# A change to a kernel

A Trainium2 kernel in Tile for eight cores. Each change is traced through the code before it is run; then its result is given, and at the end why.

## The inputs

From the reference program:

~~~python
D_MODEL = 1024
BATCH = 1
SEQ = 1024
DEPTH = 1
D_MIX = D_MODEL
SB_HEADS = 8
SB_HEAD_DIM = 64
D_SB = SB_HEADS * SB_HEAD_DIM
D_RG = D_MIX - D_SB
RG_BLOCKS = 8
RG_BLOCK_DIM = D_RG // RG_BLOCKS
CONV_WIDTH = 4
RG_C = 8.0
D_IN_PROJ = 3 * D_SB + 2 * D_RG
Q_BLOCK = 128
PEER_HEADS = 8
PEER_N_KEYS = 128
PEER_N_EXPERTS = PEER_N_KEYS * PEER_N_KEYS
PEER_D_KEY = 256
PEER_HALF = PEER_D_KEY // 2
PEER_TOPK = 16
TOKEN_CHUNK = 128
EPS = 1e-6
kernel_name = "hymba_stickbreak_rglru_peer"
_drawn_inputs = setup_float32
def setup_float32(seed: int = 0) -> dict:
    key = jax.random.key(0)
    ks = jax.random.split(key, 24)
    f32 = jnp.float32
    def nrm(k, shape, scale):
        return jax.random.normal(k, shape, f32) * scale
    def gain(k, shape):
        return 1.0 + 0.02 * jax.random.normal(k, shape, f32)
    u_a = jax.random.uniform(ks[11], (DEPTH, D_RG), f32, 0.9, 0.999)
    a_base = u_a ** (1.0 / RG_C)
    rg_lambda = jnp.log(a_base) - jnp.log1p(-a_base)
    return {
        "x": jax.random.normal(ks[0], (BATCH, SEQ, D_MODEL), f32),
        "norm_mix": gain(ks[1], (DEPTH, D_MODEL)),
        "w_in": nrm(ks[2], (DEPTH, D_MODEL, D_IN_PROJ), D_MODEL ** -0.5),
        "q_norm": gain(ks[3], (DEPTH, SB_HEAD_DIM)),
        "k_norm": gain(ks[4], (DEPTH, SB_HEAD_DIM)),
        "conv_w": nrm(ks[5], (DEPTH, CONV_WIDTH, D_RG), CONV_WIDTH ** -0.5),
        "conv_b": nrm(ks[6], (DEPTH, D_RG), 0.01),
        "rg_w_a": nrm(ks[7], (DEPTH, RG_BLOCKS, RG_BLOCK_DIM, RG_BLOCK_DIM), RG_BLOCK_DIM ** -0.5),
        "rg_b_a": nrm(ks[8], (DEPTH, D_RG), 0.01),
        "rg_w_x": nrm(ks[9], (DEPTH, RG_BLOCKS, RG_BLOCK_DIM, RG_BLOCK_DIM), RG_BLOCK_DIM ** -0.5),
        "rg_b_x": nrm(ks[10], (DEPTH, D_RG), 0.01),
        "rg_lambda": rg_lambda,
        "out_norm_sb": gain(ks[12], (DEPTH, D_SB)),
        "out_norm_rg": gain(ks[13], (DEPTH, D_RG)),
        "w_out": nrm(ks[14], (DEPTH, D_MIX, D_MODEL), D_MIX ** -0.5),
        "norm_ffn": gain(ks[15], (DEPTH, D_MODEL)),
        "peer_w_query": nrm(ks[16], (DEPTH, D_MODEL, PEER_HEADS, PEER_D_KEY), D_MODEL ** -0.5),
        "peer_sub_keys": nrm(ks[17], (DEPTH, PEER_HEADS, 2, PEER_N_KEYS, PEER_HALF), PEER_HALF ** -0.5),
        "peer_u": nrm(ks[18], (DEPTH, PEER_N_EXPERTS, D_MODEL), D_MODEL ** -0.5),
        "peer_v": nrm(ks[19], (DEPTH, PEER_N_EXPERTS, D_MODEL), PEER_HEADS ** -0.5),
    }
def setup_float32(seed=0):
    import zlib
    import numpy as np
    out = dict(_drawn_inputs(seed))
    spreads = {}
    factors = {'q_norm': 4.887,
     'k_norm': 5.635,
     'rg_b_a': 24.264,
     'rg_b_x': 8.0,
     'out_norm_sb': 10.563,
     'out_norm_rg': 10.247,
     'norm_ffn': 10.064}
    for name, (base, spread) in spreads.items():
        noise = np.random.default_rng([zlib.crc32(name.encode()), seed]).standard_normal(out[name].shape)
        drawn = base * np.exp(spread * noise) if base else spread * noise
        out[name] = __import__('jax').numpy.asarray(drawn.astype(out[name].dtype))
    for name, factor in factors.items():
        out[name] = (out[name] * factor).astype(out[name].dtype)
    return out
def setup_inputs():
    return {k: jnp.asarray(v).astype(jnp.bfloat16) for k, v in setup_float32(0).items()}
~~~

## The kernel

This version passes the check below.

~~~python
import concourse.bass as bass
import concourse.tile as tile
from concourse import mybir
from concourse.kernels.custom_comms import mesh
F32 = mybir.dt.float32
BF = mybir.dt.bfloat16
U32 = mybir.dt.uint32
ALU = mybir.AluOpType
ACT = mybir.ActivationFunctionType
AX = mybir.AxisListType
GROUPS = [list(range(8))]
ALL = ("core_a", "core_b", "hbm")
EPS = 1e-6
NEG = -1.0e9
def dbg(name, ap):
    pass
def input_shard_spec():
    return {
        "conv_w": (None, None, ALL),
        "conv_b": (None, ALL),
        "rg_w_a": (None, ALL, None, None),
        "rg_b_a": (None, ALL),
        "rg_w_x": (None, ALL, None, None),
        "rg_b_x": (None, ALL),
        "rg_lambda": (None, ALL),
        "peer_u": (None, ALL, None),
        "peer_v": (None, ALL, None),
    }
def kernel(tc, ins, outs):
    from contextlib import ExitStack
    with ExitStack() as es:
        _body(es, tc, ins, outs)
def _body(es, tc, ins, outs):
    nc = tc.nc
    V, S, G, T = nc.vector, nc.scalar, nc.gpsimd, nc.tensor
    out = outs[0]
    KB = 1024
    big = es.enter_context(tc.tile_pool(name="big", bufs=1))
    sm = es.enter_context(tc.tile_pool(name="sm", bufs=1))
    ps = es.enter_context(tc.tile_pool(name="ps", bufs=8, space=bass.MemoryType.PSUM))
    dr = es.enter_context(tc.tile_pool(name="dr", bufs=1, space=bass.MemoryType.DRAM))
    def bigt(shape, dt, off, name):
        return big.tile(shape, dt, offset=int(off * KB), name=name)
    def psum(shape=(128, 512), dt=F32):
        return ps.tile(list(shape), dt, name="pt", tag="pt")
    def powr(o, i, p):
        S.activation(out=o, in_=i, func=ACT.Ln)
        S.activation(out=o, in_=o, func=ACT.Exp, scale=p)
    pid = nc.sync.partition_id()
    ENG = mybir.EngineType
    es.enter_context(tc.manual_schedule(engines={ENG.PE, ENG.Activation, ENG.DVE}))
    xT = bigt([128, 8, 1024], BF, 80, "xT")
    UT = bigt([128, 8, 2048], BF, 0, "UT")
    keysT = bigt([128, 16, 128], BF, 198, "keysT")
    wraw = bigt([128, 8, 320], BF, 137, "wraw")
    wsrc = ins["w_in"][0].rearrange("(k p) e -> p k e", p=128)
    def wload(slot, g):
        nc.sync.dma_start(out=wraw[:, :, slot * 64:(slot + 1) * 64],
                          in_=wsrc[:, :, bass.ds(pid * 64 + g * 512, 64)])
    def xload(k):
        nc.sync.dma_start_transpose(out=xT[:, k, :], in_=ins["x"][0][:, k * 128:(k + 1) * 128])
    xload(0)
    xload(1)
    wload(0, 0)
    wload(1, 1)
    for k in range(2, 8):
        xload(k)
    for slot, g in ((3, 4), (4, 3), (2, 2)):
        wload(slot, g)
    gmix = sm.tile([128, 8], BF, name="gmix")
    cols = sm.tile([128, 16], BF, name="cols")
    gout = sm.tile([128, 8], BF, name="gout")
    wgate = sm.tile([128, 2, 64], BF, name="wgate")
    with nc.allow_non_contiguous_dma(reason="small vectors"):
        def c1(src):
            return src.rearrange("(p o) -> p o", o=1)
        q = nc.gpsimd
        q.dma_start(out=gmix[:], in_=ins["norm_mix"][0].rearrange("(k p) -> p k", p=128))
        q.dma_start(out=cols[0:64, 0:1], in_=c1(ins["q_norm"][0]))
        q.dma_start(out=cols[64:128, 0:1], in_=c1(ins["k_norm"][0]))
        for r in (slice(64, 128), slice(0, 64)):
            q.dma_start(out=cols[r, 9:10], in_=c1(ins["rg_lambda"][0]))
            q.dma_start(out=cols[r, 2:6], in_=ins["conv_w"][0].rearrange("j c -> c j"))
            q.dma_start(out=cols[r, 6:7], in_=c1(ins["conv_b"][0]))
            q.dma_start(out=cols[r, 7:8], in_=c1(ins["rg_b_a"][0]))
            q.dma_start(out=cols[r, 8:9], in_=c1(ins["rg_b_x"][0]))
            q.dma_start(out=wgate[r, 0, :], in_=ins["rg_w_a"][0, 0])
            q.dma_start(out=wgate[r, 1, :], in_=ins["rg_w_x"][0, 0])
        q.dma_start(out=gout[0:64, :], in_=ins["out_norm_sb"][0].rearrange("(r p) -> p r", p=64))
        q.dma_start(out=gout[64:128, :], in_=ins["out_norm_rg"][0].rearrange("(r p) -> p r", p=64))
    wo = bigt([128, 8, 1024], BF, 64, "wo")
    nc.sync.dma_start(out=wo[0:64], in_=ins["w_out"][0, 0:512].rearrange("(r p) n -> p r n", p=64))
    nc.sync.dma_start(out=wo[64:128], in_=ins["w_out"][0, 512:1024].rearrange("(r p) n -> p r n", p=64))
    ksrc = ins["peer_sub_keys"][0].rearrange("h p n k -> (h p n) k")
    for c in range(2):
        nc.sync.dma_start_transpose(out=keysT[:, c * 8:(c + 1) * 8, :].rearrange("p a b -> p (a b)"), in_=ksrc[c * 1024:(c + 1) * 1024, :])
    for c in range(2):
        for k in range(8):
            nc.sync.dma_start_transpose(out=UT[:, k, c * 1024:(c + 1) * 1024],
                                        in_=ins["peer_u"][0][c * 1024:(c + 1) * 1024, k * 128:(k + 1) * 128])
    wq = bigt([128, 8, 2048], BF, 32, "wq")
    wqs = ins["peer_w_query"][0].rearrange("(k p) h e -> p k (h e)", p=128)
    for k in range(0, 8, 2):
        nc.sync.dma_start(out=wq[:, k:k + 2, :], in_=wqs[:, k:k + 2, :])
    xown = bigt([128, 1024], BF, 182, "xown")
    gffr = bigt([128, 1024], BF, 184, "gffr")
    ident = sm.tile([128, 128], BF, name="ident")
    ones = sm.tile([128, 128], BF, name="ones")
    tri = sm.tile([128, 128], BF, name="tri")
    cmask = sm.tile([128, 128], BF, name="cmask")
    bones = sm.tile([128, 128], BF, name="bones")
    cst = sm.tile([128, 4], F32, name="cst")
    one1 = sm.tile([1, 1], F32, name="one1")
    V.memset(ones[:], 1.0)
    V.memset(cmask[:], 0.0)
    V.memset(bones[:], 0.0)
    V.memset(bones[0:64, 0:64], 1.0)
    V.memset(bones[64:128, 64:128], 1.0)
    V.memset(cst[:, 0:1], EPS)
    V.memset(cst[:, 1:2], 1.0e-37)
    V.memset(cst[:, 2:3], 1.0)
    V.memset(one1[:], 1.0)
    G.affine_select(out=ident[:], in_=ones[:], pattern=[[-1, 128]], compare_op=ALU.is_equal,
                    fill=0.0, base=0, channel_multiplier=1)
    G.affine_select(out=tri[:], in_=ones[:], pattern=[[-1, 128]], compare_op=ALU.is_gt,
                    fill=0.0, base=0, channel_multiplier=1)
    G.affine_select(out=cmask[:], in_=cmask[:], pattern=[[1, 128]], compare_op=ALU.is_gt,
                    fill=NEG, base=0, channel_multiplier=-1)
    iota_i = bigt([128, 128], mybir.dt.int32, 191, "iota_i")
    iota_b = sm.tile([128, 128], BF, name="iota_b")
    G.iota(iota_i[:], pattern=[[1, 128]], base=0, channel_multiplier=0)
    def b3(t, n):
        return t[:].unsqueeze(2).broadcast_to([128, 8, n])
    PH = [slice(64, 128), slice(0, 64)]
    PG = [slice(0, 64), slice(64, 128)]
    s_z = bigt([128, 9, 512], F32, 96, "s_z")
    lhi = bigt([128, 9, 512], BF, 114, "lhi")
    beta = bigt([128, 9, 512], BF, 123, "beta")
    zero = bigt([128, 512], BF, 137, "zero")
    wqk32 = bigt([128, 8, 128], F32, 142, "wqk32")
    wqkh = bigt([128, 8, 128], BF, 146, "wqkh")
    wqkl = bigt([128, 8, 128], BF, 148, "wqkl")
    wvgx = bigt([128, 8, 256], BF, 150, "wvgx")
    sq = bigt([128, 8, 1024], BF, 154, "sq")
    rt = bigt([128, 512], F32, 154, "rt")
    at = bigt([128, 512], F32, 156, "at")
    tt = bigt([128, 512], F32, 158, "tt")
    vv = bigt([128, 512], F32, 160, "vv")
    it = bigt([128, 512], BF, 162, "it")
    iy = bigt([128, 512], BF, 163, "iy")
    gu = bigt([128, 512], F32, 164, "gu")
    gxb = [bigt([128, 4 + 512], BF, 166 + 1.25 * h, f"gxb{h}") for h in range(2)]
    yb = bigt([128, 512], BF, 168.5, "yb")
    erow = bigt([128, 1024], F32, 170, "erow")
    rrow = bigt([128, 1024], F32, 174, "rrow")
    qkn = bigt([128, 1024], F32, 178, "qkn")
    rqk = bigt([128, 1024], F32, 182, "rqk")
    sqb = bigt([128, 1024], BF, 186, "sqb")
    vt = bigt([128, 8, 64], BF, 188, "vt")
    ex = bigt([128, 8, 128], BF, 189, "ex")
    exf = ex[:].rearrange("p a b -> p (a b)")
    q2 = bigt([128, 1024], BF, 192, "q2")
    k2 = bigt([128, 1024], BF, 194, "k2")
    klo = bigt([64, 1024], BF, 196, "klo")
    gmixf = sm.tile([128, 8], F32, name="gmixf")
    colsf = sm.tile([128, 16], F32, name="colsf")
    goutf = sm.tile([128, 8], F32, name="goutf")
    rcol = sm.tile([128, 8], F32, name="rcol")
    dg = sm.tile([128, 4, 64], BF, name="dg")
    spl = sm.tile([128, 4], F32, name="spl")
    H = [slice(0, 512), slice(512, 1024)]
    S.preload_act_table_set("natural_log_exp_and_others")
    V.tensor_copy(out=gmixf[:], in_=gmix[:])
    V.tensor_tensor(out=wqk32[:], in0=wraw[:, :, 0:128], in1=b3(gmixf, 128), op=ALU.mult)
    for k in range(2):
        S.activation(out=sq[:, k, :], in_=xT[:, k, :], func=ACT.Square)
    S.copy(out=wqkh[:, 0:4], in_=wqk32[:, 0:4])
    V.tensor_copy(out=wqkh[:, 4:8], in_=wqk32[:, 4:8])
    V.tensor_tensor(out=wqkl[:], in0=wqk32[:], in1=wqkh[:], op=ALU.subtract)
    pqk = [psum(), psum()]
    for k in range(8):
        if k >= 2:
            if k < 6:
                S.activation(out=sq[:, k, :], in_=xT[:, k, :], func=ACT.Square)
            else:
                V.tensor_tensor(out=sq[:, k, :], in0=xT[:, k, :], in1=xT[:, k, :], op=ALU.mult)
        if k in (3, 5, 7):
            V.tensor_tensor(out=sq[:, k - 1, :], in0=sq[:, k - 1, :], in1=sq[:, k, :], op=ALU.add)
        if k == 2:
            V.tensor_tensor(out=sq[:, 0, :], in0=sq[:, 0, :], in1=sq[:, 1, :], op=ALU.add)
        if k in (3, 5, 7):
            V.tensor_tensor(out=sq[:, 0, :], in0=sq[:, 0, :], in1=sq[:, k - 1, :], op=ALU.add)
        for h in (1, 0):
            T.matmul(pqk[h][:], wqkh[:, k, :], xT[:, k, H[h]], start=k == 0, stop=False)
            T.matmul(pqk[h][:], wqkl[:, k, :], xT[:, k, H[h]], start=False, stop=k == 7)
    pss = [psum(), psum()]
    for h in (1, 0):
        T.matmul(pss[h][:], ones[:], sq[:, 0, H[h]], start=True, stop=True)
    V.tensor_copy(out=colsf[:, 0:1], in_=cols[:, 0:1])
    V.tensor_scalar(out=colsf[0:64, 0:1], in0=colsf[0:64, 0:1], scalar1=0.125, scalar2=None, op0=ALU.mult)
    for h in (1, 0):
        S.activation(out=sqb[:, H[h]], in_=pqk[h][:], func=ACT.Square)
    for h in (1, 0):
        V.tensor_scalar(out=erow[:, H[h]], in0=pss[h][:], scalar1=EPS / 1024, scalar2=EPS * EPS, op0=ALU.mult, op1=ALU.add)
    pq = [psum(), psum()]
    for h in (1, 0):
        T.matmul(pq[h][:], bones[:], sqb[:, H[h]], start=True, stop=True)
    V.tensor_tensor(out=wvgx[:, :, 64:192], in0=wraw[:, :, 192:320], in1=b3(gmixf, 128), op=ALU.mult)
    for h in (1, 0):
        V.scalar_tensor_tensor(out=rqk[:, H[h]], in0=pq[h][:], scalar=1.0 / 64, in1=erow[:, H[h]], op0=ALU.mult, op1=ALU.add)
        powr(rqk[:, H[h]], rqk[:, H[h]], -0.5)
    V.tensor_copy(out=wvgx[:, :, 192:256], in_=wvgx[:, :, 64:128])
    V.tensor_tensor(out=wvgx[:, :, 0:64], in0=wraw[:, :, 128:192], in1=b3(gmixf, 64), op=ALU.mult)
    def rroww(h):
        S.activation(out=rrow[:, H[h]], in_=pss[h][:], func=ACT.Ln, scale=1.0 / 1024, bias=cst[:, 0:1])
        S.activation(out=rrow[:, H[h]], in_=rrow[:, H[h]], func=ACT.Exp, scale=-0.5)
    rroww(0)
    pgx = [psum(), psum()]
    for h in range(2):
        for k in range(8):
            T.matmul(pgx[h][:], wvgx[:, k, 64 + 64 * h:192 + 64 * h], xT[:, k, H[h]], start=k == 0, stop=k == 7)
    for h in (1, 0):
        V.scalar_tensor_tensor(out=qkn[:, H[h]], in0=pqk[h][:], scalar=colsf[:, 0:1], in1=rqk[:, H[h]], op0=ALU.mult, op1=ALU.mult)
        S.copy(out=q2[0:64, H[h]], in_=qkn[0:64, H[h]])
        S.copy(out=k2[0:64, H[h]], in_=qkn[64:128, H[h]])
        V.tensor_copy(out=k2[64:128, H[h]], in_=qkn[64:128, H[h]])
        V.tensor_tensor(out=klo[:, H[h]], in0=qkn[64:128, H[h]], in1=k2[64:128, H[h]], op=ALU.subtract)
        V.tensor_tensor(out=q2[64:128, H[h]], in0=qkn[0:64, H[h]], in1=q2[0:64, H[h]], op=ALU.subtract)
        if h:
            rroww(1)
    V.tensor_copy(out=colsf[:, 2:10], in_=cols[:, 2:10])
    V.tensor_scalar(out=spl[:, 0:1], in0=colsf[:, 9:10], scalar1=-1.0, scalar2=None, op0=ALU.mult)
    V.tensor_tensor(out=spl[:, 1:2], in0=spl[:, 0:1], in1=colsf[:, 9:10], op=ALU.min)
    S.activation(out=spl[:, 1:2], in_=spl[:, 1:2], func=ACT.Exp)
    S.activation(out=spl[:, 1:2], in_=spl[:, 1:2], func=ACT.Ln, bias=cst[:, 2:3])
    for j in range(4):
        for h in range(2):
            V.tensor_scalar(out=dg[PH[h], j, :], in0=ident[PH[h], PH[h]], scalar1=colsf[PH[h], 2 + j:3 + j], scalar2=None, op0=ALU.mult)
    V.memset(gxb[0][:, 0:4], 0.0)
    for h in range(2):
        V.tensor_tensor(out=gxb[h][:, 4:516], in0=pgx[h][:], in1=rrow[:, H[h]], op=ALU.mult)
    V.tensor_copy(out=gxb[1][0:64, 0:4], in_=gxb[0][64:128, 512:516])
    vps = []
    for h in range(2):
        vps.append(psum([128, 4, 64]))
        for a in range(4):
            for k in range(8):
                T.matmul(vps[h][:, a, :], xT[:, k, (4 * h + a) * 128:(4 * h + a + 1) * 128], wvgx[:, k, 0:64], start=k == 0, stop=k == 7)
    prc = psum([128, 8])
    for a in range(8):
        T.matmul(prc[:, a:a + 1], rrow[0:1, a * 128:(a + 1) * 128], one1[:], start=True, stop=True)
    V.tensor_copy(out=rcol[:], in_=prc[:])
    for h in range(2):
        V.tensor_tensor(out=vt[:, 4 * h:4 * h + 4, :], in0=vps[h][:], in1=rcol[:, 4 * h:4 * h + 4].unsqueeze(2).broadcast_to([128, 4, 64]), op=ALU.mult)
    blk = []
    off = 0
    for h in (1, 0):
        for j in reversed(range(4 * h + 4)):
            q0 = max(j * 128, h * 512)
            n = (h + 1) * 512 - q0
            blk.append((h, j, q0, n, off))
            off += n
    s_f = s_z[:].rearrange("p a b -> p (a b)")
    l_f = lhi[:].rearrange("p a b -> p (a b)")
    b_f = beta[:].rearrange("p a b -> p (a b)")
    po = {}
    rgp = {}
    for b, (h, j, q0, n, o) in enumerate(blk):
        pt = psum()
        diag = j * 128 >= h * 512
        T.matmul(pt[:, 0:n], k2[:, j * 128:(j + 1) * 128], q2[:, q0:q0 + n], start=True, stop=False)
        T.matmul(pt[:, 0:n], klo[:, j * 128:(j + 1) * 128], q2[0:64, q0:q0 + n], start=False, stop=not diag)
        if diag:
            T.matmul(pt[:, 0:128], ident[:], cmask[:], start=False, stop=True)
        S.activation(out=s_f[:, o:o + n], in_=pt[:, 0:n], func=ACT.Sigmoid, scale=-1.0)
        G.tensor_scalar(out=b_f[:, o:o + n], in0=s_f[:, o:o + n], scalar1=-1.0, scalar2=1.0, op0=ALU.mult, op1=ALU.add)
        if b == 3:
            rgp[0] = psum()
            for r in range(2):
                for jj in range(4):
                    T.matmul(rgp[0][PH[r]], dg[PH[r], jj, :], gxb[r][PH[r], 1 + jj:1 + jj + 512], start=jj == 0, stop=jj == 3)
            V.tensor_scalar(out=yb[:], in0=rgp[0][:], scalar1=colsf[:, 6:7], scalar2=None, op0=ALU.add)
            for r in range(2):
                V.tensor_tensor(out=gu[PG[r]], in0=gxb[r][PG[r], 4:516], in1=gxb[r][PG[r], 4:516], op=ALU.mult)
            V.tensor_scalar(out=gu[:], in0=gu[:], scalar1=2 * 0.7978845608028654 * 0.044715, scalar2=2 * 0.7978845608028654,
                            op0=ALU.mult, op1=ALU.add)
            for r in range(2):
                V.tensor_tensor(out=gu[PG[r]], in0=gu[PG[r]], in1=gxb[r][PG[r], 4:516], op=ALU.mult)
            V.tensor_scalar(out=spl[:, 0:1], in0=spl[:, 0:1], scalar1=0.0, scalar2=spl[:, 1:2], op0=ALU.max, op1=ALU.add)
            V.tensor_scalar(out=spl[:, 2:3], in0=spl[:, 0:1], scalar1=8.0, scalar2=None, op0=ALU.mult)
            V.tensor_scalar(out=spl[:, 3:4], in0=spl[:, 0:1], scalar1=-8.0, scalar2=None, op0=ALU.mult)
        if b == 7:
            for i, dst in ((0, rt), (1, it)):
                pt = psum()
                for r in range(2):
                    T.matmul(pt[PH[r]], wgate[PH[r], i, :], yb[PH[r]], start=True, stop=True)
                S.activation(out=dst[:], in_=pt[:], func=ACT.Sigmoid, bias=colsf[:, 7 + i:8 + i])
    S.activation(out=tt[:], in_=rt[:], func=ACT.Tanh, scale=spl[:, 2:3])
    V.tensor_tensor(out=iy[:], in0=it[:], in1=yb[:], op=ALU.mult)
    S.activation(out=gu[:], in_=gu[:], func=ACT.Sigmoid)
    S.preload_act_table_set("natural_log_exp_and_others")
    gf = rt
    V.tensor_copy(out=goutf[:], in_=gout[:])
    V.memset(zero[:], 0.0)
    lsum = {}
    state = {}
    def ln_blk(b):
        h, j, q0, n, o = blk[b]
        S.activation(out=l_f[:, o:o + n], in_=s_f[:, o:o + n], func=ACT.Ln, bias=cst[:, 1:2])
    def mm_blk(b):
        h, j, q0, n, o = blk[b]
        top = j == 4 * h + 3
        pt = psum()
        T.matmul(pt[:, 0:n], tri[:], l_f[:, o:o + n], start=True, stop=top)
        if not top:
            prev, pn = lsum[h]
            T.matmul(pt[:, n - pn:n], ones[:], prev, start=False, stop=True)
        state[b] = pt
        if top:
            lsum[h] = (l_f[:, o:o + n], n)
        elif j > 0:
            prev, pn = lsum[h]
            t = bigt([128, 512], BF, 134 + (b % 3), f"ls{b}")
            V.tensor_tensor(out=t[:, n - pn:n], in0=l_f[:, o + n - pn:o + n], in1=prev, op=ALU.add)
            if pn < n:
                V.tensor_copy(out=t[:, 0:n - pn], in_=l_f[:, o:o + n - pn])
            lsum[h] = (t[:, 0:n], n)
    def ex_blk(b):
        h, j, q0, n, o = blk[b]
        pt = state[b]
        et = bigt([128, 512], BF, 132 + (b % 2), f"et{b}")
        S.activation(out=et[:, 0:n], in_=pt[:, 0:n], func=ACT.Exp)
        V.tensor_tensor(out=b_f[:, o:o + n], in0=b_f[:, o:o + n], in1=et[:, 0:n], op=ALU.mult)
    def av_blk(b):
        h, j, q0, n, o = blk[b]
        if j == 4 * h + 3:
            po[h] = psum([64, 512])
            T.matmul(po[h][:], vt[:, 0, :], zero[:], start=True, stop=False)
        T.matmul(po[h][:, 512 - n:512], vt[:, j, :], b_f[:, o:o + n], start=False, stop=j == 0)
        if j == 0:
            V.tensor_copy(out=exf[0:64, H[h]], in_=po[h][:])
    NB = len(blk)
    ln_blk(0)
    ln_blk(1)
    for b in range(NB + 1):
        if b + 2 < NB:
            ln_blk(b + 2)
        if b < NB:
            mm_blk(b)
        if b == 0:
            S.activation(out=at[:], in_=rt[:], func=ACT.Exp, scale=spl[:, 3:4])
            V.tensor_tensor(out=vv[:], in0=at[:], in1=at[:], op=ALU.mult)
            V.scalar_tensor_tensor(out=vv[:], in0=vv[:], scalar=1.0, in1=tt[:], op0=ALU.add, op1=ALU.mult)
            V.tensor_scalar(out=vv[:], in0=vv[:], scalar1=1.0e-19, scalar2=None, op0=ALU.max)
            for r in range(2):
                G.tensor_tensor(out=gf[PH[r]], in0=gu[PG[r]], in1=gxb[r][PG[r], 4:516], op=ALU.mult)
        if b < NB:
            ex_blk(b)
        if b >= 1:
            av_blk(b - 1)
        if b == 3:
            powr(vv[:], vv[:], 0.5)
            V.tensor_tensor(out=vv[:], in0=iy[:], in1=vv[:], op=ALU.mult)
            V.tensor_tensor_scan(out=tt[PH[0]], data0=at[PH[0]], data1=vv[PH[0]], initial=0.0, op0=ALU.mult, op1=ALU.add)
            V.tensor_copy(out=spl[0:64, 1:2], in_=tt[64:128, 511:512])
        if b == 5:
            V.tensor_tensor_scan(out=tt[PH[1]], data0=at[PH[1]], data1=vv[PH[1]], initial=spl[0:64, 1:2], op0=ALU.mult, op1=ALU.add)
        if b == 7:
            V.tensor_tensor(out=exf[64:128, 0:512], in0=tt[PH[0]], in1=gf[PH[0]], op=ALU.mult)
            V.tensor_tensor(out=exf[64:128, 512:1024], in0=tt[PH[1]], in1=gf[PH[1]], op=ALU.mult)
    dbg("ex", ex[:])
    for r in range(8):
        G.tensor_scalar(out=wo[:, r, :], in0=wo[:, r, :], scalar1=goutf[:, r:r + 1], scalar2=None, op0=ALU.mult)
    nc.sync.dma_start(out=xown[:], in_=ins["x"][0, bass.ds(pid * 128, 128), :])
    nc.sync.dma_start(out=gffr[:], in_=ins["norm_ffn"][0].partition_broadcast(128))
    mx = bigt([128, 8, 128], BF, 192, "mx")
    V.tensor_copy(out=mx[:, 0, 0:8], in_=UT[:, :, 2047])
    V.tensor_copy(out=iota_b[:], in_=iota_i[:])
    mesh.tile_mesh_alltoall_device(tc, mx[:], ex[:], replica_groups=GROUPS, stream="a")
    osq = bigt([128, 8, 128], BF, 194, "osq")
    V.tensor_tensor(out=osq[:], in0=mx[:], in1=mx[:], op=ALU.mult)
    pn = psum([128, 128])
    for r in range(8):
        T.matmul(pn[:], bones[:], osq[:, r, :], start=r == 0, stop=r == 7)
    rb = bigt([128, 128], F32, 168, "rb")
    S.activation(out=rb[:], in_=pn[:], func=ACT.Ln, scale=1.0 / 512, bias=cst[:, 0:1])
    S.activation(out=rb[:], in_=rb[:], func=ACT.Exp, scale=-0.5)
    for c in range(4):
        V.tensor_tensor(out=mx[:, 2 * c:2 * c + 2, :], in0=mx[:, 2 * c:2 * c + 2, :],
                        in1=rb[:].unsqueeze(1).broadcast_to([128, 2, 128]), op=ALU.mult)
    x1 = bigt([128, 1024], F32, 176, "x1")
    hn = bigt([128, 1024], BF, 180, "hn")
    st = sm.tile([128, 4], F32, name="st")
    jk = bigt([128, 512], F32, 170, "jk")
    for h in range(2):
        pt = psum()
        for r in range(8):
            T.matmul(pt[:], mx[:, r, :], wo[:, r, H[h]], start=r == 0, stop=r == 7)
        V.tensor_tensor(out=x1[:, H[h]], in0=pt[:], in1=xown[:, H[h]], op=ALU.add)
        S.activation(out=jk[:], in_=x1[:, H[h]], func=ACT.Square, accum_out=st[:, h:h + 1])
        if h == 0:
            V.tensor_scalar(out=st[:, 2:3], in0=st[:, 0:1], scalar1=1.0 / 1024, scalar2=EPS, op0=ALU.mult, op1=ALU.add)
    dbg("x1", x1[:])
    S.activation(out=st[:, 3:4], in_=st[:, 1:2], func=ACT.Ln, scale=1.0 / 1024, bias=st[:, 2:3])
    S.activation(out=st[:, 3:4], in_=st[:, 3:4], func=ACT.Exp, scale=-0.5)
    hT = bigt([128, 8, 128], BF, 196, "hT")
    for h in range(2):
        V.scalar_tensor_tensor(out=hn[:, H[h]], in0=x1[:, H[h]], scalar=st[:, 3:4], in1=gffr[:, H[h]], op0=ALU.mult, op1=ALU.mult)
        pt = psum([128, 4, 128], BF)
        for k in range(4):
            kk = h * 4 + k
            T.transpose(pt[:, k, :], hn[:, kk * 128:(kk + 1) * 128], ident[:])
        S.copy(out=hT[:, h * 4:h * 4 + 4, :], in_=pt[:])
    x1r = bigt([128, 8, 128], F32, 186, "x1r")
    for m in range(8):
        nc.sync.dma_start(out=x1r[:, m, :], in_=x1[m * 16:(m + 1) * 16, :].rearrange("p (f n) -> p f n", f=8))
    hA = bigt([128, 8, 8, 128], BF, 144, "hA")
    mesh.tile_mesh_allgather_device(tc, hA[:].rearrange("p r k t -> p r (k t)"), hT[:].rearrange("p k t -> p (k t)"),
                                    "R p f -> S p R f", replica_groups=GROUPS, stream="b")
    Vt = bigt([128, 16, 1024], BF, 80, "Vt")
    vsrc = ins["peer_v"][0].rearrange("(i j) d -> j i d", j=128)
    for i in range(0, 16, 4):
        nc.sync.dma_start(out=Vt[:, i:i + 4, :], in_=vsrc[:, i:i + 4, :])
    qT = bigt([128, 16, 128], BF, 190, "qT")
    for c in range(4):
        pt = psum([128, 4, 128])
        for b in range(4):
            hp = c * 4 + b
            for k in range(8):
                T.matmul(pt[:, b, :], wq[:, k, hp * 128:(hp + 1) * 128], hT[:, k, :], start=k == 0, stop=k == 7)
        S.copy(out=qT[:, c * 4:c * 4 + 4, :], in_=pt[:])
    s_sb = bigt([128, 16, 128], F32, 160, "s_sb")
    for c in range(4):
        pt = psum([128, 4, 128])
        for b in range(4):
            hp = c * 4 + b
            T.matmul(pt[:, b, :], qT[:, hp, :], keysT[:, hp, :], start=True, stop=True)
        S.copy(out=s_sb[:, c * 4:c * 4 + 4, :], in_=pt[:])
    dbg("s", s_sb[:])
    top = bigt([128, 16, 16], F32, 168, "top")
    idx = bigt([128, 16, 16], U32, 169, "idx")
    idx_e = bigt([128, 16, 16, 16], BF, 40, "idx_e")
    iota_e = bigt([128, 128, 16], BF, 48, "iota_e")
    cand = bigt([128, 8, 80], F32, 170, "cand")
    best = bigt([128, 8, 16], F32, 172.5, "best")
    pos = bigt([128, 8, 16], U32, 173, "pos")
    ge = bigt([128, 8, 16], F32, 173.5, "ge")
    gb = bigt([128, 128], BF, 174, "gb")
    dec = bigt([128, 2, 8, 16], U32, 60, "dec")
    decb = bigt([128, 2, 8, 16], BF, 61, "decb")
    dt = bigt([128, 3, 8, 16], BF, 61.5, "dt")
    ab = bigt([128, 8, 2, 16], BF, 62.25, "ab")
    ij = bigt([128, 2, 8, 16], BF, 62.75, "ij")
    eq = bigt([128, 16, 16, 16], BF, 32, "eq")
    ijg = bigt([128, 3, 128], BF, 190, "ijg")
    gz = sm.tile([128, 8], F32, name="gz")
    A = bigt([128, 8, 16, 8, 16], BF, 112, "A")
    G.tensor_copy(out=iota_e[:], in_=iota_b[:].unsqueeze(2).broadcast_to([128, 128, 16]))
    def top16(n, src, val, ind, rest):
        for g in range(0, n, 2):
            pr = [(g + i, rest[i]) for i in range(2)]
            for i, _ in pr:
                V.max(out=val[:, i, 0:8], in_=src[:, i, :])
            for i, _ in pr:
                V.max_index(out=ind[:, i, 0:8], in_max=val[:, i, 0:8], in_values=src[:, i, :])
            for i, o in pr:
                V.match_replace(out=o[:], in_to_replace=val[:, i, 0:8], in_values=src[:, i, :], imm_value=-3.0e38)
            for i, o in pr:
                V.max(out=val[:, i, 8:16], in_=o[:])
            for i, o in pr:
                V.max_index(out=ind[:, i, 8:16], in_max=val[:, i, 8:16], in_values=o[:])
    def topk():
        top16(16, s_sb, top, idx, [bigt([128, 128], F32, 174.5 + 0.5 * i, f"s2_{i}") for i in range(2)])
        G.tensor_copy(out=idx_e[:], in_=idx[:].unsqueeze(3).broadcast_to([128, 16, 16, 16]))
        topv = top[:].rearrange("p (h two) k -> p h two k", two=2)
        V.tensor_tensor(out=cand[:, :, 0:16], in0=topv[:, :, 1, :], in1=topv[:, :, 0, 0:1].broadcast_to([128, 8, 16]), op=ALU.add)
        V.tensor_tensor(out=cand[:, :, 16:24], in0=topv[:, :, 0, 8:16], in1=topv[:, :, 1, 0:1].broadcast_to([128, 8, 8]), op=ALU.add)
        V.tensor_tensor(out=cand[:, :, 24:80].rearrange("p h (a b) -> p h a b", b=8),
                        in0=topv[:, :, 0, 1:8].unsqueeze(3).broadcast_to([128, 8, 7, 8]),
                        in1=topv[:, :, 1, 0:8].unsqueeze(2).broadcast_to([128, 8, 7, 8]), op=ALU.add)
        top16(8, cand, best, pos, [bigt([128, 80], F32, 174.5 + 0.5 * i, f"c2_{i}") for i in range(2)])
    def lookup():
        V.tensor_tensor(out=ge[:], in0=best[:], in1=best[:, :, 0:1].broadcast_to([128, 8, 16]), op=ALU.subtract)
        S.activation(out=ge[:], in_=ge[:], func=ACT.Exp)
        V.tensor_scalar(out=dec[:, 0], in0=pos[:], scalar1=3, scalar2=None, op0=ALU.logical_shift_right)
        V.tensor_scalar(out=dec[:, 1], in0=pos[:], scalar1=7, scalar2=None, op0=ALU.bitwise_and)
        V.tensor_copy(out=decb[:], in_=dec[:])
        V.tensor_scalar(out=dt[:, 0], in0=decb[:, 0], scalar1=2.0, scalar2=8.0, op0=ALU.is_equal, op1=ALU.mult)
        V.tensor_scalar(out=dt[:, 1], in0=decb[:, 0], scalar1=1.0, scalar2=8.0, op0=ALU.is_equal, op1=ALU.mult)
        V.scalar_tensor_tensor(out=dt[:, 2], in0=dt[:, 0], scalar=0.125, in1=decb[:, 1], op0=ALU.mult, op1=ALU.mult)
        V.tensor_tensor(out=dt[:, 1], in0=dt[:, 1], in1=decb[:, 1], op=ALU.add)
        V.tensor_tensor(out=ab[:, :, 1, :], in0=dt[:, 1], in1=dt[:, 2], op=ALU.subtract)
        V.tensor_scalar(out=decb[:, 0], in0=decb[:, 0], scalar1=-2.0, scalar2=0.0, op0=ALU.add, op1=ALU.max)
        V.tensor_tensor(out=dt[:, 0], in0=dt[:, 0], in1=decb[:, 0], op=ALU.add)
        V.tensor_tensor(out=ab[:, :, 0, :], in0=dt[:, 0], in1=dt[:, 2], op=ALU.add)
        abv = ab[:].rearrange("p h x k -> p (h x) k")
        V.tensor_tensor(out=eq[:], in0=iota_e[:, 0:16, :].unsqueeze(1).broadcast_to([128, 16, 16, 16]),
                        in1=abv.unsqueeze(2).broadcast_to([128, 16, 16, 16]), op=ALU.is_equal)
        V.tensor_tensor(out=eq[:], in0=eq[:], in1=idx_e[:], op=ALU.mult)
        for w in (8, 4, 2):
            V.tensor_tensor(out=eq[:, :, 0:w, :], in0=eq[:, :, 0:w, :], in1=eq[:, :, w:2 * w, :], op=ALU.add)
        eqx = eq[:].rearrange("p (h x) c k -> p x h c k", x=2)
        for x in range(2):
            V.tensor_tensor(out=ij[:, x], in0=eqx[:, x, :, 0, :], in1=eqx[:, x, :, 1, :], op=ALU.add)
        V.tensor_reduce(out=gz[:], in_=ge[:], axis=AX.X, op=ALU.add)
        V.reciprocal(out=gz[:], in_=gz[:])
        V.tensor_tensor(out=gb[:].rearrange("p (h k) -> p h k", h=8), in0=ge[:], in1=gz[:].unsqueeze(2).broadcast_to([128, 8, 16]), op=ALU.mult)
        dbg("ij", ij[:])
        dbg("ge", gb[:])
    def ijg_t():
        pt = psum([128, 3, 128], BF)
        T.transpose(pt[:, 0, :], ij[:, 0].rearrange("p h k -> p (h k)"), ident[:])
        T.transpose(pt[:, 1, :], ij[:, 1].rearrange("p h k -> p (h k)"), ident[:])
        T.transpose(pt[:, 2, :], gb[:], ident[:])
        V.tensor_copy(out=ijg[:], in_=pt[:])
    oh = {}
    def onehot(c):
        ohj = bigt([128, 128, 16], BF, 32 + 8 * (c % 2), f"ohj{c}")
        ohi = bigt([128, 128, 16], BF, 36 + 8 * (c % 2), f"ohi{c}")
        ts = slice(c * 16, (c + 1) * 16)
        def row(x):
            return ijg[:, x, ts].unsqueeze(1).broadcast_to([128, 128, 16])
        V.tensor_tensor(out=ohj[:], in0=iota_e[:], in1=row(1), op=ALU.is_equal)
        V.tensor_tensor(out=ohi[:], in0=iota_e[:], in1=row(0), op=ALU.is_equal)
        V.tensor_tensor(out=ohi[:], in0=ohi[:], in1=row(2), op=ALU.mult)
        oh[c] = (ohj, ohi)
    wsb = {}
    wrb = {}
    def wmat(c):
        m = c // 2
        if c % 2 == 0:
            wsb[m] = bigt([128, 8, 16, 32], BF, (52, 160)[m % 2], f"ws{m}")
            wrb[m] = bigt([128, 8, 16, 32], BF, 64 + 8 * (m % 2), f"wr{m}")
        ohj, ohi = oh[c]
        for t4 in range(4):
            pt = psum([128, 4, 128])
            for t_ in range(4):
                tl = t4 * 4 + t_
                T.matmul(pt[:, t_, :], ohj[:, :, tl], ohi[:, :, tl], start=True, stop=True)
            o = (c % 2) * 16 + t4 * 4
            S.copy(out=wsb[m][:, :, :, o:o + 4].rearrange("p s i t -> p t (s i)"), in_=pt[:])
    def wexch(m):
        mesh.tile_mesh_alltoall_device(tc, wrb[m][:].rearrange("p s i t -> p s (i t)"), wsb[m][:].rearrange("p s i t -> p s (i t)"),
                                       replica_groups=GROUPS, stream="a")
    def hmul(mu):
        m, u = mu // 2, mu % 2
        V.tensor_tensor(out=A[:, mu], in0=A[:, mu],
                        in1=wrb[m][:, :, :, u * 16:(u + 1) * 16].rearrange("p r i t -> p i r t"), op=ALU.mult)
    def ugroup(g):
        half, i = g // 16, g % 16
        pt = psum([128, 4, 128])
        for k in range(8):
            T.matmul(pt[:], UT[:, k, i * 128:(i + 1) * 128], hA[:, half * 4:half * 4 + 4, k, :], start=k == 0, stop=k == 7)
        S.activation(out=A[:, :, i, half * 4:half * 4 + 4, :].rearrange("p m r t -> p r m t"),
                     in_=pt[:].rearrange("p r (m t) -> p r m t", m=8), func=ACT.Gelu_apprx_tanh)
    def vmm(mu):
        pts = [psum(), psum()]
        for i in range(16):
            lt = A[:, mu, i].rearrange("p r t -> p (r t)")
            for h in range(2):
                T.matmul(pts[h][:], lt, Vt[:, i, h * 512:(h + 1) * 512], start=i == 0, stop=i == 15)
        return pts
    def vred(mu, pts):
        y = bigt([128, 1024], BF, 182 + 2 * (mu % 2), f"y{mu}")
        V.tensor_copy(out=y[:, 0:512], in_=pts[0][:])
        S.copy(out=y[:, 512:1024], in_=pts[1][:])
        red = sm.tile([128, 128], BF, name="red", tag="red", bufs=2)
        mesh.tile_mesh_reducescatter_device(tc, red[:], y[:], "R (S p) (f n) -> S (p f) n", sizes={"f": 8, "p": 16},
                                            replica_groups=GROUPS)
        return red
    def vout(mu, red):
        fin = sm.tile([128, 128], BF, name="fin", tag="fin", bufs=2)
        V.tensor_tensor(out=fin[:], in0=red[:], in1=x1r[:, mu, :], op=ALU.add)
        gat = dr.tile([8, 128, 128], BF, name=f"gat{mu}")
        mesh.tile_mesh_allgather_device(tc, gat[:, :, :], fin[:], "R q n -> S R q n", replica_groups=GROUPS, stream="c")
        nc.sync.dma_start(out=out[0].rearrange("(r m p) d -> m r (p d)", r=8, m=8)[mu],
                          in_=gat[:, :, :].rearrange("r q n -> r (q n)"))
    def wstep(c):
        wmat(c)
        if c % 2:
            wexch(c // 2)
    topk()
    for g in range(14):
        ugroup(g)
    lookup()
    for g in range(14, 20):
        ugroup(g)
    ijg_t()
    onehot(0)
    onehot(1)
    for g in range(20, 23):
        ugroup(g)
    g = 23
    for c in range(5):
        wstep(c)
        if c + 2 < 6:
            onehot(c + 2)
        n = (2, 2, 2, 2, 1)[c]
        for _ in range(n):
            ugroup(g)
            g += 1
    reds = {}
    hmul(0)
    hmul(1)
    for mu in range(8):
        if mu == 0:
            wstep(5)
            onehot(6)
            onehot(7)
        if mu == 1:
            wstep(6)
            wstep(7)
        if mu + 2 < 8:
            hmul(mu + 2)
        pts = vmm(mu)
        if mu:
            vout(mu - 1, reds[mu - 1])
        reds[mu] = vred(mu, pts)
    vout(7, reds[7])
~~~

## The check

Each version is built for the chip and then run in the instruction-level simulator with its race detector on. The run must end, and the outputs must be finite and agree with the reference within bounds. A version can fail by a data race, a semaphore race, a deadlock, NaN or inf, wrong values, a read of memory that it has not written, or a refusal by the build. The simulator fills memory that was never written with NaN and refuses most reads of bytes that still belong to an earlier tile. Tile gives a tile its slot at its first write; tiles of one tag take their slots in the order in which the code first writes them, while other ready work may be reordered; a deadlock over slots is found when the kernel is built.

## Change 1, to the kernel above

~~~diff
--- before.py
+++ after.py
@@ -47,47 +47,24 @@
         S.activation(out=o, in_=i, func=ACT.Ln)
         S.activation(out=o, in_=o, func=ACT.Exp, scale=p)
     pid = nc.sync.partition_id()
+    pids = nc.scalar.partition_id()
     ENG = mybir.EngineType
     es.enter_context(tc.manual_schedule(engines={ENG.PE, ENG.Activation, ENG.DVE}))
     xT = bigt([128, 8, 1024], BF, 80, "xT")
     UT = bigt([128, 8, 2048], BF, 0, "UT")
     keysT = bigt([128, 16, 128], BF, 198, "keysT")
-    wraw = bigt([128, 8, 320], BF, 137, "wraw")
+    wraw = bigt([128, 8, 320], BF, 136, "wraw")
     wsrc = ins["w_in"][0].rearrange("(k p) e -> p k e", p=128)
-    def wload(slot, g):
-        nc.sync.dma_start(out=wraw[:, :, slot * 64:(slot + 1) * 64],
-                          in_=wsrc[:, :, bass.ds(pid * 64 + g * 512, 64)])
+    def wload(q, p, slot, g):
+        q.dma_start(out=wraw[:, :, slot * 64:(slot + 1) * 64], in_=wsrc[:, :, bass.ds(p * 64 + g * 512, 64)])
     def xload(k):
         nc.sync.dma_start_transpose(out=xT[:, k, :], in_=ins["x"][0][:, k * 128:(k + 1) * 128])
-    xload(0)
-    xload(1)
-    wload(0, 0)
-    wload(1, 1)
-    for k in range(2, 8):
+    wload(nc.scalar, pids, 0, 0)
+    wload(nc.scalar, pids, 1, 1)
+    for k in range(8):
         xload(k)
     for slot, g in ((3, 4), (4, 3), (2, 2)):
-        wload(slot, g)
-    gmix = sm.tile([128, 8], BF, name="gmix")
-    cols = sm.tile([128, 16], BF, name="cols")
-    gout = sm.tile([128, 8], BF, name="gout")
-    wgate = sm.tile([128, 2, 64], BF, name="wgate")
-    with nc.allow_non_contiguous_dma(reason="small vectors"):
-        def c1(src):
-            return src.rearrange("(p o) -> p o", o=1)
-        q = nc.gpsimd
-        q.dma_start(out=gmix[:], in_=ins["norm_mix"][0].rearrange("(k p) -> p k", p=128))
-        q.dma_start(out=cols[0:64, 0:1], in_=c1(ins["q_norm"][0]))
-        q.dma_start(out=cols[64:128, 0:1], in_=c1(ins["k_norm"][0]))
-        for r in (slice(64, 128), slice(0, 64)):
-            q.dma_start(out=cols[r, 9:10], in_=c1(ins["rg_lambda"][0]))
-            q.dma_start(out=cols[r, 2:6], in_=ins["conv_w"][0].rearrange("j c -> c j"))
-            q.dma_start(out=cols[r, 6:7], in_=c1(ins["conv_b"][0]))
-            q.dma_start(out=cols[r, 7:8], in_=c1(ins["rg_b_a"][0]))
-            q.dma_start(out=cols[r, 8:9], in_=c1(ins["rg_b_x"][0]))
-            q.dma_start(out=wgate[r, 0, :], in_=ins["rg_w_a"][0, 0])
-            q.dma_start(out=wgate[r, 1, :], in_=ins["rg_w_x"][0, 0])
-        q.dma_start(out=gout[0:64, :], in_=ins["out_norm_sb"][0].rearrange("(r p) -> p r", p=64))
-        q.dma_start(out=gout[64:128, :], in_=ins["out_norm_rg"][0].rearrange("(r p) -> p r", p=64))
+        wload(nc.sync, pid, slot, g)
     wo = bigt([128, 8, 1024], BF, 64, "wo")
     nc.sync.dma_start(out=wo[0:64], in_=ins["w_out"][0, 0:512].rearrange("(r p) n -> p r n", p=64))
     nc.sync.dma_start(out=wo[64:128], in_=ins["w_out"][0, 512:1024].rearrange("(r p) n -> p r n", p=64))
@@ -104,8 +81,25 @@
         nc.sync.dma_start(out=wq[:, k:k + 2, :], in_=wqs[:, k:k + 2, :])
     xown = bigt([128, 1024], BF, 182, "xown")
     gffr = bigt([128, 1024], BF, 184, "gffr")
+    gmix = sm.tile([128, 8], BF, name="gmix")
+    cols = sm.tile([128, 16], BF, name="cols")
+    gout = sm.tile([128, 8], BF, name="gout")
+    wgate = sm.tile([128, 2, 64], BF, name="wgate")
+    with nc.allow_non_contiguous_dma(reason="small vectors"):
+        def c1(src):
+            return src.rearrange("(p o) -> p o", o=1)
+        q = nc.gpsimd
+        q.dma_start(out=gmix[:], in_=ins["norm_mix"][0].rearrange("(k p) -> p k", p=128))
+        q.dma_start(out=cols[0:64, 0:1], in_=c1(ins["q_norm"][0]))
+        q.dma_start(out=cols[64:128, 0:1], in_=c1(ins["k_norm"][0]))
     ident = sm.tile([128, 128], BF, name="ident")
     ones = sm.tile([128, 128], BF, name="ones")
+    wrm = bigt([128, 512], BF, 141, "wrm")
+    V.memset(wrm[:], 0.0)
+    def warm(n):
+        pt = psum()
+        for _ in range(n):
+            T.matmul(pt[:], wrm[:, 0:128], wrm[:], start=True, stop=True)
     tri = sm.tile([128, 128], BF, name="tri")
     cmask = sm.tile([128, 128], BF, name="cmask")
     bones = sm.tile([128, 128], BF, name="bones")
@@ -129,6 +123,17 @@
     iota_i = bigt([128, 128], mybir.dt.int32, 191, "iota_i")
     iota_b = sm.tile([128, 128], BF, name="iota_b")
     G.iota(iota_i[:], pattern=[[1, 128]], base=0, channel_multiplier=0)
+    with nc.allow_non_contiguous_dma(reason="small vectors"):
+        for r in (slice(64, 128), slice(0, 64)):
+            q.dma_start(out=cols[r, 9:10], in_=c1(ins["rg_lambda"][0]))
+            q.dma_start(out=cols[r, 2:6], in_=ins["conv_w"][0].rearrange("j c -> c j"))
+            q.dma_start(out=cols[r, 6:7], in_=c1(ins["conv_b"][0]))
+            q.dma_start(out=cols[r, 7:8], in_=c1(ins["rg_b_a"][0]))
+            q.dma_start(out=cols[r, 8:9], in_=c1(ins["rg_b_x"][0]))
+            q.dma_start(out=wgate[r, 0, :], in_=ins["rg_w_a"][0, 0])
+            q.dma_start(out=wgate[r, 1, :], in_=ins["rg_w_x"][0, 0])
+        q.dma_start(out=gout[0:64, :], in_=ins["out_norm_sb"][0].rearrange("(r p) -> p r", p=64))
+        q.dma_start(out=gout[64:128, :], in_=ins["out_norm_rg"][0].rearrange("(r p) -> p r", p=64))
     def b3(t, n):
         return t[:].unsqueeze(2).broadcast_to([128, 8, n])
     PH = [slice(64, 128), slice(0, 64)]
@@ -136,7 +141,6 @@
     s_z = bigt([128, 9, 512], F32, 96, "s_z")
     lhi = bigt([128, 9, 512], BF, 114, "lhi")
     beta = bigt([128, 9, 512], BF, 123, "beta")
-    zero = bigt([128, 512], BF, 137, "zero")
     wqk32 = bigt([128, 8, 128], F32, 142, "wqk32")
     wqkh = bigt([128, 8, 128], BF, 146, "wqkh")
     wqkl = bigt([128, 8, 128], BF, 148, "wqkl")
@@ -178,6 +182,8 @@
     V.tensor_copy(out=wqkh[:, 4:8], in_=wqk32[:, 4:8])
     V.tensor_tensor(out=wqkl[:], in0=wqk32[:], in1=wqkh[:], op=ALU.subtract)
     pqk = [psum(), psum()]
+    warm(8)
+    pss = [psum(), psum()]
     for k in range(8):
         if k >= 2:
             if k < 6:
@@ -193,9 +199,9 @@
         for h in (1, 0):
             T.matmul(pqk[h][:], wqkh[:, k, :], xT[:, k, H[h]], start=k == 0, stop=False)
             T.matmul(pqk[h][:], wqkl[:, k, :], xT[:, k, H[h]], start=False, stop=k == 7)
-    pss = [psum(), psum()]
     for h in (1, 0):
         T.matmul(pss[h][:], ones[:], sq[:, 0, H[h]], start=True, stop=True)
+    V.tensor_tensor(out=wvgx[:, :, 64:192], in0=wraw[:, :, 192:320], in1=b3(gmixf, 128), op=ALU.mult)
     V.tensor_copy(out=colsf[:, 0:1], in_=cols[:, 0:1])
     V.tensor_scalar(out=colsf[0:64, 0:1], in0=colsf[0:64, 0:1], scalar1=0.125, scalar2=None, op0=ALU.mult)
     for h in (1, 0):
@@ -205,7 +211,6 @@
     pq = [psum(), psum()]
     for h in (1, 0):
         T.matmul(pq[h][:], bones[:], sqb[:, H[h]], start=True, stop=True)
-    V.tensor_tensor(out=wvgx[:, :, 64:192], in0=wraw[:, :, 192:320], in1=b3(gmixf, 128), op=ALU.mult)
     for h in (1, 0):
         V.scalar_tensor_tensor(out=rqk[:, H[h]], in0=pq[h][:], scalar=1.0 / 64, in1=erow[:, H[h]], op0=ALU.mult, op1=ALU.add)
         powr(rqk[:, H[h]], rqk[:, H[h]], -0.5)
@@ -246,6 +251,7 @@
         for a in range(4):
             for k in range(8):
                 T.matmul(vps[h][:, a, :], xT[:, k, (4 * h + a) * 128:(4 * h + a + 1) * 128], wvgx[:, k, 0:64], start=k == 0, stop=k == 7)
+    warm(4)
     prc = psum([128, 8])
     for a in range(8):
         T.matmul(prc[:, a:a + 1], rrow[0:1, a * 128:(a + 1) * 128], one1[:], start=True, stop=True)
@@ -301,30 +307,33 @@
     S.preload_act_table_set("natural_log_exp_and_others")
     gf = rt
     V.tensor_copy(out=goutf[:], in_=gout[:])
-    V.memset(zero[:], 0.0)
+    for r in range(8):
+        V.tensor_scalar(out=wo[:, r, :], in0=wo[:, r, :], scalar1=goutf[:, r:r + 1], scalar2=None, op0=ALU.mult)
     lsum = {}
     state = {}
     def ln_blk(b):
         h, j, q0, n, o = blk[b]
         S.activation(out=l_f[:, o:o + n], in_=s_f[:, o:o + n], func=ACT.Ln, bias=cst[:, 1:2])
+    def ls_blk(b):
+        h, j, q0, n, o = blk[b]
+        if j == 4 * h + 3:
+            lsum[b] = (l_f[:, o:o + n], n)
+        elif j > 0:
+            prev, pn = lsum[b - 1]
+            t = bigt([128, 512], BF, 134 + (b % 7), f"ls{b}")
+            V.tensor_tensor(out=t[:, n - pn:n], in0=l_f[:, o + n - pn:o + n], in1=prev, op=ALU.add)
+            if pn < n:
+                V.tensor_copy(out=t[:, 0:n - pn], in_=l_f[:, o:o + n - pn])
+            lsum[b] = (t[:, 0:n], n)
     def mm_blk(b):
         h, j, q0, n, o = blk[b]
         top = j == 4 * h + 3
         pt = psum()
         T.matmul(pt[:, 0:n], tri[:], l_f[:, o:o + n], start=True, stop=top)
         if not top:
-            prev, pn = lsum[h]
+            prev, pn = lsum[b - 1]
             T.matmul(pt[:, n - pn:n], ones[:], prev, start=False, stop=True)
         state[b] = pt
-        if top:
-            lsum[h] = (l_f[:, o:o + n], n)
-        elif j > 0:
-            prev, pn = lsum[h]
-            t = bigt([128, 512], BF, 134 + (b % 3), f"ls{b}")
-            V.tensor_tensor(out=t[:, n - pn:n], in0=l_f[:, o + n - pn:o + n], in1=prev, op=ALU.add)
-            if pn < n:
-                V.tensor_copy(out=t[:, 0:n - pn], in_=l_f[:, o:o + n - pn])
-            lsum[h] = (t[:, 0:n], n)
     def ex_blk(b):
         h, j, q0, n, o = blk[b]
         pt = state[b]
@@ -335,18 +344,21 @@
         h, j, q0, n, o = blk[b]
         if j == 4 * h + 3:
             po[h] = psum([64, 512])
-            T.matmul(po[h][:], vt[:, 0, :], zero[:], start=True, stop=False)
+            T.matmul(po[h][:], vt[:, 0, :], wrm[:], start=True, stop=False)
         T.matmul(po[h][:, 512 - n:512], vt[:, j, :], b_f[:, o:o + n], start=False, stop=j == 0)
         if j == 0:
             V.tensor_copy(out=exf[0:64, H[h]], in_=po[h][:])
     NB = len(blk)
-    ln_blk(0)
-    ln_blk(1)
-    for b in range(NB + 1):
-        if b + 2 < NB:
-            ln_blk(b + 2)
-        if b < NB:
-            mm_blk(b)
+    for b in range(3):
+        ln_blk(b)
+        ls_blk(b)
+    mm_blk(0)
+    for b in range(NB + 2):
+        if b + 3 < NB:
+            ln_blk(b + 3)
+            ls_blk(b + 3)
+        if b + 1 < NB:
+            mm_blk(b + 1)
         if b == 0:
             S.activation(out=at[:], in_=rt[:], func=ACT.Exp, scale=spl[:, 3:4])
             V.tensor_tensor(out=vv[:], in0=at[:], in1=at[:], op=ALU.mult)
@@ -356,8 +368,8 @@
                 G.tensor_tensor(out=gf[PH[r]], in0=gu[PG[r]], in1=gxb[r][PG[r], 4:516], op=ALU.mult)
         if b < NB:
             ex_blk(b)
-        if b >= 1:
-            av_blk(b - 1)
+        if b >= 2:
+            av_blk(b - 2)
         if b == 3:
             powr(vv[:], vv[:], 0.5)
             V.tensor_tensor(out=vv[:], in0=iy[:], in1=vv[:], op=ALU.mult)
@@ -369,8 +381,6 @@
             V.tensor_tensor(out=exf[64:128, 0:512], in0=tt[PH[0]], in1=gf[PH[0]], op=ALU.mult)
             V.tensor_tensor(out=exf[64:128, 512:1024], in0=tt[PH[1]], in1=gf[PH[1]], op=ALU.mult)
     dbg("ex", ex[:])
-    for r in range(8):
-        G.tensor_scalar(out=wo[:, r, :], in0=wo[:, r, :], scalar1=goutf[:, r:r + 1], scalar2=None, op0=ALU.mult)
     nc.sync.dma_start(out=xown[:], in_=ins["x"][0, bass.ds(pid * 128, 128), :])
     nc.sync.dma_start(out=gffr[:], in_=ins["norm_ffn"][0].partition_broadcast(128))
     mx = bigt([128, 8, 128], BF, 192, "mx")
@@ -378,10 +388,12 @@
     V.tensor_copy(out=iota_b[:], in_=iota_i[:])
     mesh.tile_mesh_alltoall_device(tc, mx[:], ex[:], replica_groups=GROUPS, stream="a")
     osq = bigt([128, 8, 128], BF, 194, "osq")
+    warm(8)
     V.tensor_tensor(out=osq[:], in0=mx[:], in1=mx[:], op=ALU.mult)
     pn = psum([128, 128])
     for r in range(8):
         T.matmul(pn[:], bones[:], osq[:, r, :], start=r == 0, stop=r == 7)
+    warm(6)
     rb = bigt([128, 128], F32, 168, "rb")
     S.activation(out=rb[:], in_=pn[:], func=ACT.Ln, scale=1.0 / 512, bias=cst[:, 0:1])
     S.activation(out=rb[:], in_=rb[:], func=ACT.Exp, scale=-0.5)
@@ -580,35 +592,30 @@
         if c % 2:
             wexch(c // 2)
     topk()
-    for g in range(14):
+    for g in range(11):
         ugroup(g)
     lookup()
-    for g in range(14, 20):
+    for g in range(11, 17):
         ugroup(g)
     ijg_t()
     onehot(0)
     onehot(1)
-    for g in range(20, 23):
+    for g in range(17, 20):
         ugroup(g)
-    g = 23
-    for c in range(5):
+    g = 20
+    for c in range(7):
         wstep(c)
-        if c + 2 < 6:
+        if c + 2 < 8:
             onehot(c + 2)
-        n = (2, 2, 2, 2, 1)[c]
-        for _ in range(n):
-            ugroup(g)
-            g += 1
+        for _ in range(2):
+            if g < 32:
+                ugroup(g)
+                g += 1
     reds = {}
     hmul(0)
     hmul(1)
     for mu in range(8):
-        if mu == 0:
-            wstep(5)
-            onehot(6)
-            onehot(7)
         if mu == 1:
-            wstep(6)
             wstep(7)
         if mu + 2 < 8:
             hmul(mu + 2)
~~~

### Trace

1. The diff, hunk by hunk.
   - `pids`; `wraw` moves from 137 to 136; slots 0 and 1 load on the scalar queue.
   - The small-vector loads are split and moved later on gpsimd.
   - `wrm` is new at 141, with `warm(n)` on PSUM tag `pt`.
   - `zero` is removed.
   - `warm(8)` goes before the `pqk` matmuls and `pss` is created earlier; the `wvgx[:, :, 64:192]` product moves up.
   - `warm(4)` goes before `prc`.
   - The `wo` scaling moves from G to V.
   - `ls_blk` is split out with 7 offsets; `lsum` is keyed by b.
   - `mm_blk` runs one trip ahead and `av_blk` lags two.
   - `warm(8)` and `warm(6)` surround `pn`.
   - The ugroup counts change; `wstep(5)` and `wstep(6)` now come before `hmul(0)`.

2. Addresses. `wraw` is 8*320*2 = 5120 bytes, so 136..141. `wrm` is 512*2 = 1 KiB, so 141..142. `wqk32` begins at 142. The `ls` tiles are 1 KiB at 134 + b%7, at most 140..141. `et` takes 132..134 and `beta` ends at 132. These meet without overlap, except `ls` over `wraw`. Its last reads are the `wvgx` products on V, and V is also the writer of `ls`, much later. `A` covers 112..144 and so `wrm`, but is first written in `ugroup(0)`, after the last `warm(6)`.

3. Loads on the scalar queue. Does the register belong to the engine that uses it? `wload(nc.scalar, pids, ...)` uses `pids = nc.scalar.partition_id()`, and the sync loads use `pid`. Slots 0 and 1 (columns 0:128) come from scalar and slots 3, 4, 2 from sync, so all 320 columns are written. The scalar loads are plain copies; every transpose stays on sync, so there is still one transposing stream. The Trainium skill's DMA page says only transposing streams must be kept apart.

4. Late small vectors. Could a column be read before its load? `gmix` and column 0 load first. Columns 2:10, `wgate` and `gout` are all traced before `colsf[:, 2:10]`, the gate matmuls and `goutf`. Columns 2..5, 6, 7, 8 and 9 are each filled for both halves. Every reader is after its writer, under the same names.

5. `wrm` in two roles. `V.memset(wrm[:], 0.0)` precedes every matmul on it. It is [128, 512] BF, so `vt[:, 0, :]` against it gives the [64, 512] output that `zero` gave, all zeros. `warm` gives [128, 512] F32, one bank, start and stop on each matmul, and nothing reads it.

6. PSUM slots at the start. First writes go: warm, pqk1, pqk0, pss1, pss0, pq1, pq0, pgx0: eight. pgx1 is the ninth and can take the warm tile's slot, which has no reader. The two `vps` tiles follow the `qkn` reads of `pqk` in the code; the last `pss` read, `rroww(1)`, and the `gxb` reads of `pgx` also come earlier. Each of those readers depends only on work earlier in the code, so no circle of waits forms here.

7. The moved `wvgx` product waits on V for slots 3 and 4 of `wraw`. Those sync DMAs need nothing from V. It costs time only.

8. The attention loop. NB = 12: b = 0..7 for h = 1 (j = 7..0), b = 8..11 for h = 0.
   - Prologue: ln and ls for 0, 1, 2, then mm 0. `ls_blk(0)` stores the slice with n = 128; `ls_blk(1)` has n = 256, pn = 128 and fills both halves.
   - Trip 0: ln/ls 3, mm 1 (reads `lsum[0]`), ex 0.
   - Trip 6: ln/ls 9, mm 7 (reads `lsum[6]`, j = 1, present), ex 6, av 4.
   - Trips 12 and 13: only av 10 and av 11. b = 8 is a top, so it reads no predecessor.
   
   Does `ls9` at 136 overwrite `ls2` too soon? `ls2` is read by `ls_blk(3)` in trip 0 and `mm_blk(3)` in trip 2; `ls9` comes in trip 6. `ls10` at 137 follows `ls3`, last read by `mm_blk(4)` in trip 3. Order holds.

9. PSUM in the loop: at most two score tiles plus one or two `po`. av(b-2) uses `b_f` after ex(b-2) in an earlier trip. `exf[0:64]` is completed by av 7 in trip 9 and av 11 in trip 13, before the all-to-all. `exf[64:128]` is written at b = 7.

10. `wo` on V: `goutf` is copied from `gout` just before, and the scalar is an F32 [128, 1] column. The loads of `wo` and the later matmuls are on either side. The SBUF bf16 in-place operation has identical access on both sides.

11. The warm matmuls around `pn` read `wrm` alone; `pn` holds its own slot.

12. The tail. ugroups: 11 + 6 + 3 = 20, then two per trip for c = 0..5 reach 32; trip 6 adds none. `onehot` runs 2..7 in c = 0..5, each after the `wmat` that used its offsets. `wstep(7)` at mu = 1 uses `oh[7]`, made after `wstep(5)`. All of `A` is written before `hmul(0)`.

13. The exchange buffers. `wrb[2]` and `wrb[0]` are both at 64. `wexch(2)` is now traced at c = 5, before `hmul(0)` and `hmul(1)` read `wrb[0]`. Is the data lost, or does a circle close? A tile's release depends on all its accessors, later ones included, so the first write of `wrb[2]` must come after `hmul(1)`. The starting code shows this mechanism: `wexch(3)` at mu = 1 is traced before `hmul(3)`, which reads `wrb[1]` at the same 72.

14. A circle needs something that V, PE or Activation runs before `hmul(1)` and that waits for `wexch(2)`. Between them: `wmat(6)` writes `wsb[3]` at 160, which waits for `wexch(1)` only; `onehot(7)` waits for `wmat(5)`; the `hmul`s wait for `wexch(0)` and the ugroups. `wrb[2]` is first read by `hmul(4)` at mu = 2, and `wsb[2]` at 52 is not replaced. `wexch(3)` follows on stream "a", after `hmul(3)`. No circle appears. The inside of the mesh helper is not printed; the verdict does not lean on it.

15. Weighing. No step found an unwritten read, a changed number or a closed loop of waits. The riskiest access is the write of `wrb[2]` over `wrb[0]`. It is held by the release after `hmul(1)`, whose own inputs come from `wexch(0)` and the ugroups. The forecast is a pass.

Verdict before the run: it passes the check (chance of passing: 82 in 100).

### Result

The version passed the check.

## Why change 1 passed

A near version deadlocked:

~~~text
concourse.bass_interp.DeadlockException: Deadlock detected!
Tile q2_230 (needed by I-347, InstTensorCopy from kernel.py::229) is waiting for a slot of tag 'offset=196608 bytes=2048 bufs=1 align_bytes=32' of pool 'big' (bufs=1); live tiles on the bytes of that tag's free slots: wrm_165.
Tile xown_154 (needed by I-702, InstDMACopy from kernel.py::384) is waiting for a slot of tag 'offset=186368 bytes=2048 bufs=1 align_bytes=32' of pool 'big' (bufs=1); live tiles on the bytes of that tag's free slots: rqk_226.
[cut]
~~~

From that version to this one:

~~~diff
--- before.py
+++ after.py
@@ -54,5 +54,5 @@
     UT = bigt([128, 8, 2048], BF, 0, "UT")
     keysT = bigt([128, 16, 128], BF, 198, "keysT")
-    wraw = bigt([128, 8, 320], BF, 137, "wraw")
+    wraw = bigt([128, 8, 320], BF, 136, "wraw")
     wsrc = ins["w_in"][0].rearrange("(k p) e -> p k e", p=128)
     def wload(q, p, slot, g):
@@ -95,5 +95,5 @@
     ident = sm.tile([128, 128], BF, name="ident")
     ones = sm.tile([128, 128], BF, name="ones")
-    wrm = bigt([128, 512], BF, 191.5, "wrm")
+    wrm = bigt([128, 512], BF, 141, "wrm")
     V.memset(wrm[:], 0.0)
     def warm(n):
@@ -321,5 +321,5 @@
         elif j > 0:
             prev, pn = lsum[b - 1]
-            t = bigt([128, 512], BF, 134 + (b % 8), f"ls{b}")
+            t = bigt([128, 512], BF, 134 + (b % 7), f"ls{b}")
             V.tensor_tensor(out=t[:, n - pn:n], in0=l_f[:, o + n - pn:o + n], in1=prev, op=ALU.add)
             if pn < n:
~~~

The riskiest placement is `wrm`. It is written early and read late: by `warm(8)` and `warm(6)` around `pn`, and in between by `av_blk` in place of `zero`. Its bytes must therefore stay free of any other tile until after the `pn` stage.

`wrm = bigt([128, 512], BF, 141, "wrm")` occupies 141 to 142 KiB. `wraw` at 136 is 5120 bytes and ends at 141, `wqk32` starts at 142, and `134 + (b % 7)` ends at 141. The next tile over those bytes is `A` (112 to 144), first written by `ugroup(0)`, after the last warm matmul.

The near version put `wrm` at 191.5, so it held 191.5 to 192.5. `q2` starts at 192 (offset 196608) and is first written by the `S.copy(out=q2[0:64, H[h]]` loop, before the later uses of `wrm`. The message names exactly this: `q2_230` waits for a slot on bytes where `wrm_165` is live. A tile's release depends on all its accessors. The late warm matmuls read only `wrm`, but their PSUM tiles, like `po`, carry the tag `pt`, and tiles of one tag are first written in the order of the code. They therefore come behind the score tiles, whose matmuls read `q2`. So `q2` waits for the release of `wrm`, and the last readers of `wrm` wait for `q2`: a circle. The `xown_154` line, blocked by live `rqk_226`, is likely a consequence, since `rqk` is read in that same loop.

Moving `wraw` to 136 clears the kilobyte at 141.

On a chip. No chip run of this version is shown, and a pass in the simulator leaves that open.

The trace in hindsight. Step 2 decided it: it adds up `wraw`, `ls` and `wqk32`, finds none of them on the kilobyte of `wrm`, and places `A` after the last `warm(6)`. It does not spell out that an early-written, late-read tile could close a circle over slots. The 5120 bytes, the blocks 0..7 and 8..11, and the ugroup count of 32 recount correctly.

Step 2 holds: among the tiles it adds up, only `ls` lies over `wraw`, whose last reads are the `wvgx` products on V. It leaves unsaid that `A` also lies over the end of `s_z` and over `lhi`, `beta`, `et` and `ls`, all last used in the code before `ugroup(0)`.

Step 3 is false in "only transposing streams must be kept apart": the Trainium skill's DMA page also wants a transpose kept apart from remote writes between cores. The scalar loads are ordinary local copies, which that page lets run beside a transpose, so the step's conclusion stands.

Step 14 says the mesh helper's inside is not printed. The pass settles the simulator's doubts on steps 6 and 13.

To carry over. When a change adds a fixed-offset tile that is written early and read late, add up its bytes against every tile first written between its first and last access, since any overlap there can close a circle over slots.
